# Rework of the output-product phases: weight and activation block pairing, phase boundaries, deferred evacuation, and small-tile allocation

A Trainium2 kernel in Tile, reviewed for correctness before it was run.

## The reference

~~~python
import jax, jax.numpy as jnp
from jax import lax
import numpy as np
D_MODEL = 2048
BATCH = 1
SEQ = 512
DEPTH = 2
CHUNK = 64
N_A_LAYERS = DEPTH // 2
N_B_LAYERS = DEPTH - N_A_LAYERS
HG_KDIM = 128
HG_HEADS = D_MODEL // HG_KDIM
HG_VDIM = D_MODEL // HG_HEADS
HG_FDIM = HG_HEADS * HG_KDIM
HG_BLOCK = CHUNK // 4
FOX_HDIM = 128
FOX_HEADS = D_MODEL // FOX_HDIM
Q_BLOCK = 128
FORGET_BIAS_INIT = 2.0
EPS = 1e-6
kernel_name = "hgrn2_fox_yoco_streaming_trunk"
def rmsnorm(x, w):
    xf = x.astype(jnp.float32)
    y = xf * lax.rsqrt(jnp.mean(xf * xf, axis=-1, keepdims=True) + EPS)
    return (y * w.astype(jnp.float32)).astype(x.dtype)
def head_rmsnorm(x, w):
    xf = x.astype(jnp.float32)
    return xf * lax.rsqrt(jnp.mean(xf * xf, axis=-1, keepdims=True) + EPS) * w.astype(jnp.float32)
def hgrn2_chunkwise(q, k, v, g):
    B, H, T, dk = q.shape
    dv = v.shape[-1]
    n = T // HG_BLOCK
    def to_blocks(a):
        return jnp.moveaxis(a.reshape(B, H, n, HG_BLOCK, a.shape[-1]), 2, 0)
    mask = jnp.tril(jnp.ones((HG_BLOCK, HG_BLOCK), dtype=bool))[:, :, None]
    def step(S, blk):
        qc, kc, vc, gc = blk
        b = jnp.cumsum(gc, axis=-2)
        diff = b[..., :, None, :] - b[..., None, :, :]
        decay = jnp.exp(jnp.where(mask, diff, -jnp.inf))
        A = jnp.einsum('bhtd,bhsd,bhtsd->bhts', qc, kc, decay)
        o = (jnp.einsum('bhts,bhse->bhte', A, vc)
             + jnp.einsum('bhtd,bhde->bhte', qc * jnp.exp(b), S))
        b_last = b[..., -1:, :]
        S = (jnp.exp(b_last[..., 0, :])[..., None] * S
             + jnp.einsum('bhsd,bhse->bhde', kc * jnp.exp(b_last - b), vc))
        return S, o
    S0 = jnp.zeros((B, H, dk, dv), jnp.float32)
    _, o = lax.scan(step, S0, (to_blocks(q), to_blocks(k), to_blocks(v), to_blocks(g)))
    return jnp.moveaxis(o, 0, 2).reshape(B, H, T, dv)
def hgrn2_layer(x, norm_w, w_in, lb, out_norm_w, w_out):
    B, T, _ = x.shape
    h = rmsnorm(x, norm_w)
    proj = h @ w_in
    q = proj[..., :HG_FDIM]
    fz = proj[..., HG_FDIM:2 * HG_FDIM]
    i = proj[..., 2 * HG_FDIM:2 * HG_FDIM + D_MODEL]
    gate = proj[..., 2 * HG_FDIM + D_MODEL:]
    heads_k = lambda a: a.reshape(B, T, HG_HEADS, HG_KDIM).astype(jnp.float32).transpose(0, 2, 1, 3)
    q, fz = heads_k(q), heads_k(fz)
    i = i.reshape(B, T, HG_HEADS, HG_VDIM).astype(jnp.float32).transpose(0, 2, 1, 3)
    lb = lb.reshape(HG_HEADS, 1, HG_KDIM)
    log_f = jnp.logaddexp(jnp.log(lb), jnp.log1p(-lb) + jax.nn.log_sigmoid(fz))
    k = (1.0 - lb) * jax.nn.sigmoid(-fz)
    o = hgrn2_chunkwise(q, k, i, log_f)
    o = head_rmsnorm(o.transpose(0, 2, 1, 3), out_norm_w.reshape(HG_HEADS, HG_VDIM))
    o = o.reshape(B, T, D_MODEL) * jax.nn.silu(gate.astype(jnp.float32))
    return x + (o.astype(x.dtype) @ w_out)
def shared_kv(x, norm_w, w_kvf, f_bias, k_norm_w):
    B, T, _ = x.shape
    h = rmsnorm(x, norm_w)
    kvf = h @ w_kvf
    k = kvf[..., :D_MODEL].reshape(B, T, FOX_HEADS, FOX_HDIM)
    v = kvf[..., D_MODEL:2 * D_MODEL].reshape(B, T, FOX_HEADS, FOX_HDIM)
    fz = kvf[..., 2 * D_MODEL:].astype(jnp.float32) + f_bias.astype(jnp.float32)
    k = head_rmsnorm(k, k_norm_w).transpose(0, 2, 1, 3)
    v = v.astype(jnp.float32).transpose(0, 2, 1, 3)
    F = jnp.cumsum(jax.nn.log_sigmoid(fz), axis=1).transpose(0, 2, 1)
    return k, v, F
def forgetting_attention(q, k, v, F):
    T = q.shape[2]
    scale = FOX_HDIM ** -0.5
    local = jnp.arange(Q_BLOCK)
    outs = []
    for blk in range(T // Q_BLOCK):
        q0 = blk * Q_BLOCK
        kend = q0 + Q_BLOCK
        s = (jnp.einsum('bhqd,bhkd->bhqk', q[:, :, q0:kend], k[:, :, :kend]) * scale
             + F[:, :, q0:kend, None] - F[:, :, None, :kend])
        causal = (q0 + local)[:, None] >= jnp.arange(kend)[None, :]
        p = jax.nn.softmax(jnp.where(causal, s, -jnp.inf), axis=-1)
        outs.append(jnp.einsum('bhqk,bhkd->bhqd', p, v[:, :, :kend]))
    return jnp.concatenate(outs, axis=2)
def fox_layer(x, norm_w, w_in, q_norm_w, out_norm_w, w_out, k, v, F):
    B, T, _ = x.shape
    h = rmsnorm(x, norm_w)
    proj = h @ w_in
    q = proj[..., :D_MODEL].reshape(B, T, FOX_HEADS, FOX_HDIM)
    gate = proj[..., D_MODEL:]
    q = head_rmsnorm(q, q_norm_w).transpose(0, 2, 1, 3)
    o = forgetting_attention(q, k, v, F)
    o = head_rmsnorm(o.transpose(0, 2, 1, 3), out_norm_w.reshape(FOX_HEADS, FOX_HDIM))
    o = o.reshape(B, T, D_MODEL) * jax.nn.silu(gate.astype(jnp.float32))
    return x + (o.astype(x.dtype) @ w_out)
def setup_inputs(seed: int = 0) -> dict:
    key = jax.random.key(seed)
    ks = jax.random.split(key, 16)
    D = D_MODEL
    s = D ** -0.5
    nrm = jax.random.normal
    return {
        "x": nrm(ks[0], (BATCH, SEQ, D), jnp.float32),
        "a_norm_w": 1.0 + 0.02 * nrm(ks[1], (N_A_LAYERS, D), jnp.float32),
        "a_w_in": s * nrm(ks[2], (N_A_LAYERS, D, 2 * HG_FDIM + 2 * D), jnp.float32),
        "a_lb_logits": 0.1 * nrm(ks[3], (N_A_LAYERS, HG_FDIM), jnp.float32),
        "a_out_norm_w": 1.0 + 0.02 * nrm(ks[4], (N_A_LAYERS, D), jnp.float32),
        "a_w_out": s * nrm(ks[5], (N_A_LAYERS, D, D), jnp.float32),
        "kv_norm_w": 1.0 + 0.02 * nrm(ks[6], (D,), jnp.float32),
        "kv_w": s * nrm(ks[7], (D, 2 * D + FOX_HEADS), jnp.float32),
        "kv_f_bias": FORGET_BIAS_INIT + 0.1 * nrm(ks[8], (FOX_HEADS,), jnp.float32),
        "k_norm_w": 1.0 + 0.02 * nrm(ks[9], (FOX_HDIM,), jnp.float32),
        "b_norm_w": 1.0 + 0.02 * nrm(ks[10], (N_B_LAYERS, D), jnp.float32),
        "b_w_in": s * nrm(ks[11], (N_B_LAYERS, D, 2 * D), jnp.float32),
        "b_q_norm_w": 1.0 + 0.02 * nrm(ks[12], (N_B_LAYERS, FOX_HDIM), jnp.float32),
        "b_out_norm_w": 1.0 + 0.02 * nrm(ks[13], (N_B_LAYERS, D), jnp.float32),
        "b_w_out": s * nrm(ks[14], (N_B_LAYERS, D, D), jnp.float32),
    }
def reference(x, a_norm_w, a_w_in, a_lb_logits, a_out_norm_w, a_w_out,
              kv_norm_w, kv_w, kv_f_bias, k_norm_w,
              b_norm_w, b_w_in, b_q_norm_w, b_out_norm_w, b_w_out):
    lb_all = jnp.cumsum(jax.nn.softmax(a_lb_logits.astype(jnp.float32), axis=0), axis=0)
    lb_all = lb_all - lb_all[0:1]
    k = v = F = None
    for layer in range(DEPTH):
        if layer < N_A_LAYERS:
            x = hgrn2_layer(x, a_norm_w[layer], a_w_in[layer], lb_all[layer],
                            a_out_norm_w[layer], a_w_out[layer])
        else:
            if layer == N_A_LAYERS:
                k, v, F = shared_kv(x, kv_norm_w, kv_w, kv_f_bias, k_norm_w)
            j = layer - N_A_LAYERS
            x = fox_layer(x, b_norm_w[j], b_w_in[j], b_q_norm_w[j], b_out_norm_w[j],
                          b_w_out[j], k, v, F)
    return x
_drawn_inputs = setup_inputs
def setup_inputs(seed=0):
    import zlib
    import numpy as np
    out = dict(_drawn_inputs(seed))
    spreads = {}
    factors = {'a_out_norm_w': 4.596,
     'kv_norm_w': 4.797,
     'kv_f_bias': 2.848,
     'k_norm_w': 7.198,
     'b_norm_w': 4.87,
     'b_q_norm_w': 8.0,
     'b_out_norm_w': 6.08}
    for name, (base, spread) in spreads.items():
        noise = np.random.default_rng([zlib.crc32(name.encode()), seed]).standard_normal(out[name].shape)
        drawn = base * np.exp(spread * noise) if base else spread * noise
        out[name] = __import__('jax').numpy.asarray(drawn.astype(out[name].dtype))
    for name, factor in factors.items():
        out[name] = (out[name] * factor).astype(out[name].dtype)
    return out
~~~

## The kernel before

This version passed the check below.

~~~python
from contextlib import ExitStack
import concourse.bass as bass
import concourse.tile as tile
from concourse import mybir
from concourse.masks import make_identity
from concourse._compat import with_exitstack
F32 = mybir.dt.float32
F32R = mybir.dt.float32r
U8 = mybir.dt.uint8
AF = mybir.ActivationFunctionType
ALU = mybir.AluOpType
AX = mybir.AxisListType
P = 128
T = 512
D = 2048
KT = 16
H = 16
NW = 4
EPS = 1e-6
NEG = -1e30
ACT_SET_LN_EXP = 6
RATE_A, RATE_B = 2, 1
AOFF = (0, 512, 1024, 896)
@with_exitstack
def hgrn2_fox(ctx, tc, io):
    nc = tc.nc
    V, S, G, PE = nc.vector, nc.scalar, nc.gpsimd, nc.tensor
    cp = ctx.enter_context(tc.tile_pool(name="cp", bufs=1))
    sb = ctx.enter_context(tc.tile_pool(name="sb", bufs=1))
    ps = ctx.enter_context(tc.tile_pool(name="ps", bufs=1, space=bass.MemoryType.PSUM))
    cur = {}
    dr = ctx.enter_context(tc.tile_pool(name="dr", bufs=1, space=bass.MemoryType.DRAM))
    uid = [0]
    def nt(tag, shape, bufs, dt=F32, pool=None):
        uid[0] += 1
        return (pool or sb).tile(list(shape), dt, tag=tag, name=f"{tag}_{uid[0]}", bufs=bufs)
    def const(tag, shape, dt=F32):
        return cp.tile(list(shape), dt, tag=tag, name=tag)
    def view(t, offset, dims):
        return bass.AP(t.tensor, t.offset + offset, [t.ap[0], *dims])
    def rd(t):
        return t.bitcast(F32)
    def tmp():
        return mt("t", (P, T), 4)
    def bank():
        return nt("mx", (P, T), 4, pool=ps)
    def mt(tag, shape, bufs=1, dt=F32):
        return nt(tag, shape, bufs, dt, cur["sb"])
    def phase(name):
        if cur:
            cur["ctx"].close()
        cur["ctx"] = c = ExitStack()
        cur["quick"] = name[0] == "o"
        cur["sb"] = c.enter_context(tc.tile_pool(name=f"sb{name}", bufs=1, reuse_waits="tile"))
    phase("a")
    tasks = []
    turn, due = [0], [0.0]
    reached = set()
    def pump(n):
        while n > 0 and tasks:
            two = len(tasks) > 1 and ("half", tasks[0][0]) in reached
            turn[0] = (turn[0] + 1) % 2 if two else 0
            try:
                next(tasks[turn[0]][1])
                n -= 1
            except StopIteration:
                tasks.pop(turn[0])
                turn[0] = 0
    def flush():
        while tasks:
            pump(1000)
    def need(*what):
        while what[1] >= 0 and what not in reached:
            assert tasks
            pump(1)
    eps = const("eps", (P, 1))
    G.memset(eps, EPS)
    ones_f = tmp()
    G.memset(ones_f[:, :P], 1.0)
    ones = const("ones", (P, P), F32R)
    V.tensor_copy(ones, ones_f[:, :P])
    ident = const("ident", (P, P))
    make_identity(nc, ident)
    vec = {}
    def load_vec(name, eng=nc.sync):
        ap = io[name]
        t = const(f"v_{name}", ap.shape)
        eng.dma_start(t, ap)
        vec[name] = t
    load_vec("a_norm_w", S)
    def w_tiles(shape):
        n = 2 if cur["quick"] else 3
        return mt("wh", shape, n, F32R), mt("wl", shape, n, F32R)
    def w_split(r, kt, scales):
        h, l = w_tiles((P, T))
        if scales is None:
            split(r, h, l)
        else:
            n = T // len(scales)
            for i, w in enumerate(scales):
                c = slice(i * n, (i + 1) * n)
                S.activation(h[:, c], r[:, c], AF.Copy, scale=w[:, kt : kt + 1])
                V.scalar_tensor_tensor(
                    l[:, c], r[:, c], w[:, kt : kt + 1], rd(h)[:, c], op0=ALU.mult, op1=ALU.subtract
                )
        return h, l
    def w_sums(r):
        m = mt("wm", (P, 2, 4, P), 2)
        V.tensor_add(m[:, :, 0:2, :], r[:, :, 2:4, :], view(r, 0, [[4 * P, 2], [0, 2], [1, P]]))
        V.tensor_add(m[:, :, 2, :], m[:, :, 0, :], r[:, :, 3, :])
        V.tensor_add(m[:, :, 3, :], m[:, :, 2, :], r[:, :, 1, :])
        return m
    def w_split_quick(r, m):
        h, l = w_tiles((P, 2, 7, P))
        split(r[:, :, 1:4, :], h[:, :, 0:3, :], l[:, :, 0:3, :])
        split(m, h[:, :, 3:7, :], l[:, :, 3:7, :])
        return [(h[:, i, :, :], l[:, i, :, :]) for i in range(2)]
    class Chunks:
        def __init__(self):
            self.todo = []
            self.raw = []
            self.parts = []
        def add(self, ap, scales):
            for k in range(KT // 2):
                self.todo.append((ap[k], False, scales, 2 * k))
        def add_quick(self, ap):
            for k in range(KT // 4):
                self.todo.append((ap[k], True, None, 0))
        def load(self):
            if not self.todo:
                return
            ap, quick, scales, kt = self.todo.pop(0)
            r = nt("wr", (P, 2 * T), 2)
            nc.sync.dma_start(r, ap)
            if quick:
                self.raw.append((lambda r=r.rearrange("p (a b c) -> p a b c", a=2, c=P): w_split_quick(r, w_sums(r)), 2))
            else:
                for i in range(2):
                    self.raw.append((lambda v=r[:, i * T : (i + 1) * T], k=kt + i: [w_split(v, k, scales)], 1))
        def split(self):
            if self.raw:
                fn, _ = self.raw.pop(0)
                self.parts.extend(fn())
        def take(self):
            if not self.parts:
                self.split()
            return self.parts.pop(0)
    wts = Chunks()
    Xh, Xl = [None] * KT, [None] * KT
    def new_x(kt):
        Xh[kt] = nt(f"xh{kt}", (P, T), 1, F32R)
        Xl[kt] = nt(f"xl{kt}", (P, T), 1, F32R)
        return Xh[kt], Xl[kt]
    def group(evac, token_major=False, rate=3, before=None):
        banks = [nt(f"gm{j}", (P, T), 1, pool=ps) for j in range(4)]
        for kt in range(KT):
            if kt % 2 == 0:
                wts.load()
            if before:
                before(kt)
            if not wts.parts:
                wts.split()
            h, l = wts.take()
            if not wts.parts:
                wts.split()
            for j in range(4):
                c = slice(j * P, (j + 1) * P)
                f, e = kt == 0, kt == KT - 1
                if token_major:
                    xh, xl = Xh[kt][:, c], Xl[kt][:, c]
                    PE.matmul(banks[j], xh, h, start=f, stop=False)
                    PE.matmul(banks[j], xh, l, start=False, stop=False)
                    PE.matmul(banks[j], xl, h, start=False, stop=e)
                else:
                    PE.matmul(banks[j], h[:, c], Xh[kt], start=f, stop=False)
                    PE.matmul(banks[j], h[:, c], Xl[kt], start=False, stop=False)
                    PE.matmul(banks[j], l[:, c], Xh[kt], start=False, stop=e)
                if e:
                    evac(j, banks[j])
            due[0] += rate
            pump(int(due[0]))
            due[0] %= 1
    TN = 256
    def quick_prep(p, y):
        kt = p + KT // 2
        b11, b12, b21, b22 = y[p][:, :TN], y[p][:, TN:], y[kt][:, :TN], y[kt][:, TN:]
        m = mt("tm", (P, 4, TN), 1)
        V.tensor_sub(m[:, 0, :], b12, b11)
        G.tensor_sub(m[:, 2, :], b12, b22)
        V.tensor_sub(m[:, 1, :], b22, m[:, 0, :])
        V.tensor_sub(m[:, 3, :], b21, m[:, 1, :])
        th = mt(f"th{p}", (P, 3, TN), 1, F32R)
        tl = mt(f"tl{p}", (P, 3, TN), 1, F32R)
        split(m[:, 0, :], Xh[p][:, TN:], Xl[p][:, TN:])
        split(m[:, 1:4, :], th, tl)
        return th, tl
    def quick(banks, prep, evac, before=None):
        half = lambda i: banks[i // 2][:, (i % 2) * TN : (i % 2 + 1) * TN]
        for p in range(KT // 2):
            if p % 2 == 0:
                wts.load()
            if before:
                before(p)
            if not wts.parts:
                wts.split()
            h, l = wts.take()
            if not wts.parts:
                wts.split()
            th, tl = prep[p]
            kt = p + KT // 2
            lo, hi = slice(0, TN), slice(TN, T)
            f, e = p == 0, p == KT // 2 - 1
            for i, (a, xh, xl) in enumerate((
                (2, Xh[p][:, lo], Xl[p][:, lo]),
                (5, th[:, 0, :], tl[:, 0, :]),
                (1, th[:, 2, :], tl[:, 2, :]),
                (3, Xh[p][:, hi], Xl[p][:, hi]),
                (0, Xh[kt][:, lo], Xl[kt][:, lo]),
                (6, Xh[kt][:, hi], Xl[kt][:, hi]),
                (4, th[:, 1, :], tl[:, 1, :]),
            )):
                o = half(i)
                PE.matmul(o, h[:, a, :], xh, start=f and i % 2 == 0, stop=False)
                PE.matmul(o, h[:, a, :], xl, start=False, stop=False)
                PE.matmul(o, l[:, a, :], xh, start=False, stop=e and (i % 2 == 1 or i == 6))
        evac(*banks)
    def quick_sum(r1, r2, o1, o2, p16, p45, p23, p7):
        e = tmp()
        u = tmp()[:, :TN]
        S.copy(e, p16)
        V.tensor_sub(u, e[:, :TN], e[:, TN:])
        V.tensor_sub(e[:, TN:], u, p45[:, TN:])
        V.tensor_sub(u, p7[:, :TN], u)
        V.tensor_add(e, p23, e)
        d = tmp()
        V.tensor_add(
            d.rearrange("p (a c) -> p a c", a=2), p45.rearrange("p (a c) -> p a c", a=2), view(u, 0, [[0, 2], [1, TN]])
        )
        V.tensor_add(o1, e, r1)
        V.tensor_add(o2, d, r2)
    def quick_groups(y, residual, evac):
        prep = [quick_prep(p, y) for p in range(4)]
        def run():
            for u in range(6):
                k = 4 + 2 * u
                r = [residual(k), residual(k + 1)]
                banks = [nt(f"gm{j}", (P, T), 1, pool=ps) if u % 2 == 0 else bank() for j in range(4)]
                quick(
                    banks, prep, lambda *p, k=k, r=r: evac(k, r, p),
                    before=(lambda p: p < 4 and prep.append(quick_prep(4 + p, y))) if u == 0 else None,
                )
        return run
    def sum_parts(x, out_bank):
        half = P // 2
        s = x
        hl = mt("sl", (P, T), 2, F32R)
        V.tensor_add(s[:half], x[:half], x[half:])
        V.tensor_copy(hl[:half], s[:half])
        V.tensor_sub(hl[half:], s[:half], rd(hl)[:half])
        PE.matmul(out_bank, ones, hl, start=True, stop=True)
    def rsqrt_mean(out, sums, n):
        S.activation(out, sums, AF.Ln, scale=1.0 / n, bias=eps)
        S.activation(out, out, AF.Exp, scale=-0.5)
    class Norm:
        def __init__(self):
            self.acc = nt("rstd", (P, T), 1)
            self.n = 0
        def add(self, x):
            if self.n == 0:
                S.activation(self.acc, x, AF.Square)
            else:
                q = nt("z", (P, T), 4)
                S.activation(q, x, AF.Square)
                G.tensor_add(self.acc, self.acc, q)
            self.n += 1
        def finish(self):
            b = bank()
            sum_parts(self.acc, b)
            self.row = nt("rstd", (P, T), 1)
            rsqrt_mean(self.row, b, D)
            b2 = bank()
            for w in range(NW):
                PE.transpose(b2[:, w * P : (w + 1) * P], self.row[:, w * P : (w + 1) * P], ident)
            self.col = nt("rstdc", (P, NW, 1), 1)
            V.tensor_copy(self.col, b2.rearrange("p (w c) -> p w c", c=P)[:, :, 0:1])
    def log_sigmoid(out, z, l):
        S.activation(l, z, AF.Abs)
        S.activation(l, l, AF.Exp, scale=-1.0)
        S.activation(l, l, AF.Ln, bias=1.0)
        V.scalar_tensor_tensor(out, z, 0.0, l, op0=ALU.min, op1=ALU.subtract)
    Y = [None] * H
    def gate_evac(norm, h0):
        def evac(j, bk):
            h = h0 + j
            new = Y[h] is None
            if new:
                Y[h] = nt(f"y{h}", (P, T), 1)
            z = Y[h] if new else nt("z", (P, T), 4)
            V.tensor_mul(z, bk, norm.row)
            l = tmp()
            log_sigmoid(l, z, l)
            S.activation(l, l, AF.Exp)
            G.tensor_mul(z, z, l)
            if not new:
                V.tensor_mul(Y[h], Y[h], z)
        return evac
    def out_norm(h, o_bank, w):
        o = tmp()
        S.copy(o, o_bank)
        q = tmp()
        S.activation(q, o, AF.Square)
        b = bank()
        sum_parts(q, b)
        r = q
        rsqrt_mean(r, b, P)
        if Y[h] is None:
            Y[h] = nt(f"y{h}", (P, T), 1)
            V.scalar_tensor_tensor(Y[h], o, w[:, h : h + 1], r, op0=ALU.mult, op1=ALU.mult)
        else:
            V.scalar_tensor_tensor(o, o, w[:, h : h + 1], r, op0=ALU.mult, op1=ALU.mult)
            V.tensor_mul(Y[h], Y[h], o)
    VV = [None] * H
    def v_evac(norm, h0):
        def evac(j, bk):
            if j == 0:
                need("done", h0 - 3)
                for h in range(h0, h0 + 4):
                    VV[h] = mt("v", (P, NW, P), 6)
            for i in range(4):
                S.activation(VV[h0 + i][:, j, :], bk[:, i * P : (i + 1) * P], AF.Copy, scale=norm.col[:, j, :])
        return evac
    def attend(h, ah, al):
        vh = mt("vh", (P, NW, P), 1, F32R)
        vl = mt("vl", (P, NW, P), 1, F32R)
        split(VV[h], vh, vl)
        o = bank()
        for w in range(NW):
            a = slice(AOFF[w], AOFF[w] + T - w * P)
            t = slice(w * P, T)
            PE.matmul(o[:, t], vh[:, w, :], ah[:, a], start=w == 0, stop=False)
            PE.matmul(o[:, t], vh[:, w, :], al[:, a], start=False, stop=False)
            PE.matmul(o[:, t], vl[:, w, :], ah[:, a], start=False, stop=w == NW - 1)
        return o
    def split(src, h, l):
        S.copy(h, src)
        return V.tensor_sub(l, src, rd(h))
    norm0 = Norm()
    wv, wqf, wg = io["wa_v"], io["wa_qf"], io["wa_g"]
    order_a = "q0 v0 q1 q2 v1 q3 g0 q4 v2 q5 q6 v3 q7 g1 g2 g3".split()
    for name in order_a:
        wts.add({"q": wqf, "v": wv, "g": wg}[name[0]][int(name[1])], None)
    wts.add(io["wa_o"][0], None)
    for g in range(6):
        wts.add_quick(io["wa_q"][g])
    xs = []
    def fetch_x():
        kt = len(xs)
        if kt < KT:
            xs.append(nt(f"y{kt}", (P, T), 1))
            nc.sync.dma_start(xs[kt], io["x"][kt])
    for kt in range(2):
        fetch_x()
    wts.load()
    fetch_x()
    fetch_x()
    def load_x(kt):
        fetch_x()
        x = xs[kt]
        h, l = new_x(kt)
        w = vec["a_norm_w"][:, kt : kt + 1]
        S.activation(h, x, AF.Copy, scale=w)
        V.scalar_tensor_tensor(l, x, w, rd(h), op0=ALU.mult, op1=ALU.subtract)
        norm0.add(x)
        if 2 <= kt < 2 + len(setup):
            setup[kt - 2]()
        if kt == KT - 1:
            norm0.finish()
    setup = []
    for n in ("lb", "a_out_norm_w", "kv_norm_w", "b_norm_w", "b_out_norm_w", "k_norm_w", "q_norm_w", "f_bias"):
        load_vec(n)
    lb = const("lbv", (P, H))
    one_m = const("one_m", (P, H))
    log_lb = const("log_lb", (P, H))
    log_1m = const("log_1m", (P, H))
    diff = const("diff", (P, H))
    def lower_bounds():
        lbl = vec["lb"]
        V.tensor_sub(lb, lbl, lbl)
        S.activation(lb, lb, AF.Exp)
        V.reciprocal(one_m, lb)
        V.tensor_mul(lb, lb, one_m)
        V.tensor_sub(lb, lb, lb)
        S.activation(log_1m, lb, AF.Ln, scale=-1.0, bias=1.0)
        V.tensor_scalar(out=log_lb, in0=lb, scalar1=2.0**-60, scalar2=None, op0=ALU.max)
        S.activation(log_lb, log_lb, AF.Ln)
        V.tensor_scalar(out=one_m, in0=lb, scalar1=0.0, scalar2=NEG, op0=ALU.is_le, op1=ALU.mult)
        V.tensor_add(log_lb, log_lb, one_m)
        V.tensor_sub(diff, log_1m, log_lb)
    setup.append(lower_bounds)
    def mask(name, m, d, q0):
        n = 4 - q0
        g = P // (4 * m)
        u = const(name, (P, g * n * m), U8)
        def make():
            f = tmp()
            fv = f[:, : g * n * m].rearrange("p (g q r) -> p g q r", g=g, q=n)
            G.memset(f[:, : g * n * m], 1.0)
            G.affine_select(
                out=fv, in_=fv, pattern=[[-4 * m, g], [-m, n], [0, m]], compare_op=ALU.is_ge,
                fill=0.0, base=m * (d - q0), channel_multiplier=1,
            )
            G.affine_select(
                out=fv, in_=fv, pattern=[[4 * m, g], [m, n], [0, m]], compare_op=ALU.is_ge,
                fill=0.0, base=m * (q0 - d) + m - 1, channel_multiplier=-1,
            )
            V.tensor_copy(u, f[:, : g * n * m])
        setup.append(make)
        return u
    masks = {(1, 0): mask("m1_0", 1, 0, 0)}
    for m in (1, 4, 16):
        for d in (1, 2, 3):
            masks[m, d] = mask(f"m{m}_{d}", m, d, d)
    ats = [const(f"at{i}", (P, NW, P)) for i in range(2)]
    setup.append(lambda: [V.memset(t, 0.0) for t in ats])
    QA, KA, GA = [None] * H, [None] * H, [None] * H
    def qf_evac(h0):
        def evac(j, bk):
            h = h0 + j // 2
            need("qk", h - 3)
            need("g", h - 2)
            if j % 2 == 0:
                QA[h] = mt("q", (P, T), 3)
                V.tensor_mul(QA[h], bk, norm0.row)
                return
            z = nt("z", (P, T), 4)
            V.tensor_mul(z, bk, norm0.row)
            ls, l = tmp(), tmp()
            log_sigmoid(ls, z, l)
            V.scalar_tensor_tensor(l, z, 0.0, l, op0=ALU.max, op1=ALU.add)
            KA[h] = mt("k", (P, T), 3)
            b1 = log_1m[:, h : h + 1]
            S.activation(KA[h], l, AF.Exp, scale=-1.0, bias=b1)
            S.activation(l, ls, AF.Abs, bias=diff[:, h : h + 1])
            S.activation(l, l, AF.Exp, scale=-1.0)
            S.activation(l, l, AF.Ln, bias=1.0)
            V.tensor_scalar(
                out=ls, in0=ls, scalar1=b1, scalar2=log_lb[:, h : h + 1], op0=ALU.add, op1=ALU.max
            )
            GA[h] = mt("g", (P, T), 2)
            G.tensor_add(GA[h], ls, l)
        return evac
    def put_scores(at, lv, w0, nwin, col, width, m, d, q0):
        mk = masks[m, d]
        n = (4 - q0) * m
        g = P // (4 * m)
        out = view(at, w0 * P + q0 * m, [[P, nwin], [4 * m, g], [1, n]])
        data = view(lv, col, [[width, nwin], [n, g], [1, n]])
        mv = view(mk, 0, [[0, nwin], [n, g], [1, n]])
        V.copy_predicated(out, mv, data)
    def win_scores(lv, base, w, kh, kl, mh, ml, n):
        c = slice(w * P, (w + 1) * P)
        PE.matmul(lv[:, base : base + n], kh[:, c], mh, start=True, stop=False)
        PE.matmul(lv[:, base : base + n], kh[:, c], ml, start=False, stop=False)
        PE.matmul(lv[:, base : base + n], kl[:, c], mh, start=False, stop=True)
    def k_tiles():
        return mt("kh", (P, T), 2, F32R), mt("kl", (P, T), 2, F32R)
    def k_split(h, k):
        kh, kl = k_tiles()
        split(k, kh, kl)
        return kh, kl
    def m_tiles(h):
        return mt("mh", (P, 768), 2, F32R), mt("ml", (P, 768), 2, F32R)
    def lv_bank():
        return bank()
    def mix_a(h):
        q, k, g = QA[h], KA[h], GA[h]
        at = ats[h % 2]
        b = h % 2
        e = mt("e", (P, 4, T))
        t1 = mt(f"t1{b}", (P, 3, P))
        e3 = view(e, 3 * T + 3, [[4, P]])
        G.tensor_add(e[:, 1, 1:], g[:, 1:], g[:, :-1])
        G.tensor_add(e[:, 2, 2:], e[:, 1, 2:], g[:, :-2])
        G.tensor_add(t1[:, 0, :], view(e, 2 * T + 3, [[4, P]]), view(g, 0, [[4, P]]))
        S.activation(e[:, 0, :], g, AF.Exp)
        S.activation(e[:, 1, 1:], e[:, 1, 1:], AF.Exp)
        S.activation(e[:, 2, 2:], e[:, 2, 2:], AF.Exp)
        S.activation(e3, t1[:, 0, :], AF.Exp)
        reached.add(("g", h))
        yield
        kh, kl = k_split(h, k)
        pr = mt("pr", (P, NW, 192), 1)
        for d, c0 in ((1, 0), (2, 96), (3, 160)):
            n = 4 - d
            V.tensor_mul(
                view(pr, c0, [[192, NW], [n, 32], [1, n]]),
                view(q, d, [[P, NW], [4, 32], [1, n]]),
                view(e, (d - 1) * T + d, [[P, NW], [4, 32], [1, n]]),
            )
        yield
        for w0 in (0, 2):
            mh, ml = m_tiles(h)
            for dst, src, step, n in ((0, q, P, P), (P, pr, 192, 192)):
                d = [[320, 2], [1, n]]
                split(view(src, w0 * step, [[step, 2], [1, n]]), view(mh, dst, d), view(ml, dst, d))
            if w0:
                V.tensor_mul(
                    view(q, 0, [[4, P], [1, 4]]),
                    view(q, 0, [[4, P], [1, 4]]),
                    view(e, 0, [[4, P], [T + 1, 4]]),
                )
                V.tensor_mul(
                    view(k, 0, [[4, P], [1, 3]]),
                    view(k, 0, [[4, P], [1, 3]]),
                    view(e, 2 * T + 3, [[4, P], [-T, 3]]),
                )
            yield
            for i in range(2):
                lv = lv_bank()
                c = slice(i * 320, (i + 1) * 320)
                win_scores(lv, 0, w0 + i, kh, kl, mh[:, c], ml[:, c], 320)
                for d, c0 in ((0, 0), (1, P), (2, P + 96), (3, P + 160)):
                    put_scores(at, lv, w0 + i, 1, c0, T, 1, d, d)
                yield
        n = P
        tt = t1
        for m in (4, 16):
            nxt = mt(f"tn{m}{b}", (P, 3, n // 4))
            G.memset(tt[:, 1:3, 0:2], 0.0)
            G.tensor_add(tt[:, 1, 1:], tt[:, 0, 1:], tt[:, 0, :-1])
            G.tensor_add(tt[:, 2, 2:], tt[:, 1, 2:], tt[:, 0, :-2])
            G.tensor_add(nxt[:, 0, :], view(tt, 2 * n + 3, [[4, n // 4]]), view(tt, 0, [[4, n // 4]]))
            ex = tt
            S.activation(ex, tt, AF.Exp)
            kh, kl = k_split(h, k)
            gr = T // (4 * m)
            gw = P // (4 * m)
            pr = mt("pr", (P, NW, 96), 1)
            for p in (2, 3):
                V.tensor_mul(
                    view(pr, (p - 2) * m, [[96, NW], [2 * m, gw], [1, m]]),
                    view(q, p * m, [[P, NW], [4 * m, gw], [1, m]]),
                    view(ex, p - 1, [[4 * gw, NW], [4, gw], [0, m]]),
                )
            V.tensor_mul(
                view(pr, 64, [[96, NW], [m, gw], [1, m]]),
                view(q, 3 * m, [[P, NW], [4 * m, gw], [1, m]]),
                view(ex, n + 2, [[4 * gw, NW], [4, gw], [0, m]]),
            )
            yield
            mh, ml = m_tiles(h)
            d = [[192, NW], [3 * m, gw], [1, 3 * m]]
            split(view(q, m, [[P, NW], [4 * m, gw], [1, 3 * m]]), view(mh, 0, d), view(ml, 0, d))
            d = [[192, NW], [1, 96]]
            split(pr, view(mh, 96, d), view(ml, 96, d))
            qv = view(q, m, [[4 * m, gr], [m, 3], [1, m]])
            V.tensor_mul(qv, qv, view(ex, 0, [[4, gr], [n + 1, 3], [0, m]]))
            kv = view(k, 0, [[4 * m, gr], [m, 3], [1, m]])
            V.tensor_mul(kv, kv, view(ex, 2 * n + 3, [[4, gr], [-n, 3], [0, m]]))
            yield
            for w0 in (0, 2):
                lv = lv_bank()
                for w in (w0, w0 + 1):
                    c = slice(w * 192, (w + 1) * 192)
                    win_scores(lv, (w - w0) * 192, w, kh, kl, mh[:, c], ml[:, c], 192)
                for d, c0 in ((1, 0), (2, 96), (3, 160)):
                    put_scores(at, lv, w0, 2, c0, 192, m, d, d)
                yield
            tt, n = nxt, n // 4
        q64 = view(q, 64, [[P, NW], [1, 64]])
        k64 = view(k, 0, [[P, NW], [1, 64]])
        d = [[64, NW], [1, 64]]
        kh, kl = k_tiles()
        split(k64, view(kh, 0, d), view(kl, 0, d))
        mh, ml = m_tiles(h)
        split(q64, view(mh, 0, d), view(ml, 0, d))
        e8 = mt(f"e8{b}", (P, 8))
        S.activation(e8, tt[:, 0, :], AF.Exp)
        V.tensor_mul(q64, q64, view(e8, 0, [[2, 4], [0, 64]]))
        V.tensor_mul(k64, k64, view(e8, 1, [[2, 4], [0, 64]]))
        tw = mt(f"tw{b}", (P, 4))
        ew = mt(f"ew{b}", (P, 4))
        G.tensor_add(tw[:, 0:3], view(tt, 0, [[2, 3]]), view(tt, 1, [[2, 3]]))
        G.tensor_add(tw[:, 3:4], tw[:, 1:2], tw[:, 2:3])
        S.activation(ew, tw, AF.Exp)
        yield
        lv = lv_bank()
        for w in range(2):
            c = slice(w * P, (w + 1) * P)
            win_scores(lv, w * P, w, kh, kl, mh[:, c], ml[:, c], P)
        for i in range(2):
            V.tensor_copy(
                view(at, i * P + 64, [[2 * P, 2], [1, 64]])[0:64],
                view(lv, i * 64, [[P, 2], [1, 64]])[i * 64 : (i + 1) * 64],
            )
        yield
        kh, kl = k_split(h, k)
        mh, ml = m_tiles(h)
        d = [[384, 2], [1, P]]
        split(q[:, P : 3 * P].rearrange("p (a c) -> p a c", c=P), view(mh, 0, d), view(ml, 0, d))
        split(q[:, 3 * P :], mh[:, 640:768], ml[:, 640:768])
        pr = mt("pr", (P, 3, P), 1)
        for i, (w, j) in enumerate(((2, 1), (3, 3), (3, 2))):
            V.tensor_scalar(
                out=pr[:, i, :], in0=q[:, w * P : (w + 1) * P], scalar1=ew[:, j : j + 1], scalar2=None, op0=ALU.mult
            )
        split(pr[:, 0:2, :].rearrange("p a c -> p (a c)"), mh[:, 128:384], ml[:, 128:384])
        split(pr[:, 2, :], mh[:, 512:640], ml[:, 512:640])
        reached.update((("qk", h), ("half", h)))
        yield
        while VV[h] is None:
            yield
        ah = mt("ah", (P, 1280), 1, F32R)
        al = mt("al", (P, 1280), 1, F32R)
        for w in range(NW):
            c = slice(AOFF[w], AOFF[w] + P)
            split(at[:, w, :], ah[:, c], al[:, c])
        for part in (((0, 0, 384), (2, 384, 128)), ((1, 0, 256),)):
            lv = lv_bank()
            for w, base, n in part:
                c = slice((0, 384, 640)[w], (0, 384, 640)[w] + n)
                win_scores(lv, base, w, kh, kl, mh[:, c], ml[:, c], n)
            for w, b0, n in part:
                c = slice(AOFF[w] + P, AOFF[w] + P + n)
                split(lv[:, b0 : b0 + n], ah[:, c], al[:, c])
        o = attend(h, ah, al)
        out_norm(h, o, vec["a_out_norm_w"])
        reached.add(("done", h))
        yield
    for name in order_a:
        kind, i = name[0], int(name[1])
        before = load_x if name == order_a[0] else None
        if kind == "q":
            group(qf_evac(2 * i), before=before, rate=RATE_A)
            tasks.append((2 * i, mix_a(2 * i)))
            tasks.append((2 * i + 1, mix_a(2 * i + 1)))
        elif kind == "v":
            group(v_evac(norm0, 4 * i), token_major=True, rate=RATE_A)
        else:
            group(gate_evac(norm0, 4 * i), rate=RATE_A)
    Yd = [None] * KT
    def y_split(kt):
        need("done", kt)
        h, l = new_x(kt)
        split(Y[kt], h, l)
        Yd[kt], Y[kt] = Y[kt], None
    xr_d = io["x"]
    x1_d = [dr.tile([P, T], F32, tag=f"x1d{kt}", name=f"x1d{kt}") for kt in range(KT)]
    norm1 = Norm()
    X1 = [None] * KT
    order_b = "q0 v0 q1 q2 v1 g0 q3 q4 v2 g1 q5 q6 v3 q7 g2 g3".split()
    nb, nk = vec["b_norm_w"], vec["kv_norm_w"]
    for name in order_b:
        ap = io[{"q": "wb_qk", "v": "wb_v", "g": "wb_g"}[name[0]]][int(name[1])]
        wts.add(ap, {"q": (nb, nk), "v": (nk,), "g": (nb,)}[name[0]])
    wts.add(io["wb_o"][0], None)
    for g in range(6):
        wts.add_quick(io["wb_q"][g])
    def res_a(kt):
        r = nt("z", (P, T), 4)
        nc.sync.dma_start(r, xr_d[kt])
        return r
    def x1_done(kt):
        nc.sync.dma_start(x1_d[kt], X1[kt])
        norm1.add(X1[kt])
    def out_a_evac():
        res = [res_a(j) for j in range(4)]
        def evac(j, bk):
            X1[j] = nt(f"y{j}", (P, T), 1)
            V.tensor_add(X1[j], bk, res[j])
            x1_done(j)
        return evac
    def quick_a(k, r, p):
        for kt in (k, k + 1):
            X1[kt] = nt(f"y{kt}", (P, T), 1)
        quick_sum(*r, X1[k], X1[k + 1], *p)
        x1_done(k)
        x1_done(k + 1)
    def out_product(evac0, residual, evac, rate, name):
        rest = []
        def before(kt):
            y_split(kt)
            if kt == KT - 1:
                flush()
                phase(name)
                rest.append(quick_groups(Yd, residual, evac))
        group(evac0, before=before, rate=rate)
        rest[0]()
    out_product(out_a_evac(), res_a, quick_a, RATE_A, "oa")
    phase("b")
    def x1_split(kt):
        h, l = new_x(kt)
        split(X1[kt], h, l)
        X1[kt] = None
        if kt == KT - 1:
            norm1.finish()
    wf = mt("t", (P, KT, H), 4)
    nc.sync.dma_start(wf, io["wb_f"])
    wfs = mt("wfs", (P, KT, 48), 1, F32R)
    V.memset(wfs.bitcast(F32), 0.0)
    V.tensor_mul(wf, wf, view(nk, 0, [[1, KT], [0, H]]))
    V.tensor_copy(wfs[:, :, 0:H], wf)
    V.tensor_sub(wfs[:, :, 32 : 32 + H], wf, rd(wfs)[:, :, 0:H])
    f_d = dr.tile([H, T], F32, tag="fd", name="fd")
    def forget():
        b = bank()
        for kt in range(KT):
            PE.matmul(b[0:48], wfs[:, kt, :], Xh[kt], start=kt == 0, stop=False)
            PE.matmul(b[0:48], wfs[:, kt, :], Xl[kt], start=False, stop=kt == KT - 1)
        z = nt("z", (P, T), 4)
        S.copy(z[0:H], b[32 : 32 + H])
        V.tensor_add(z[0:H], z[0:H], b[0:H])
        V.tensor_mul(z[0:H], z[0:H], norm1.row[0:H])
        V.tensor_scalar(out=z[0:H], in0=z[0:H], scalar1=vec["f_bias"], scalar2=None, op0=ALU.add)
        l = tmp()
        log_sigmoid(l[0:H], z[0:H], l[0:H])
        f = tmp()
        V.tensor_tensor_scan(f[0:H], l[0:H], l[0:H], initial=0.0, op0=ALU.add, op1=ALU.bypass)
        nc.sync.dma_start(f_d, f[0:H])
    QB, KB = [None] * H, [None] * H
    def qk_evac(h0):
        def evac(j, bk):
            h = h0 + j % 2
            need("qk", h - 3)
            t = mt("q" if j < 2 else "k", (P, T), 3)
            (QB if j < 2 else KB)[h] = t
            V.tensor_mul(t, bk, norm1.row)
        return evac
    def head_norm(z, w, th, tl):
        q = tmp()
        S.activation(q, z, AF.Square)
        b = bank()
        sum_parts(q, b)
        r = q
        rsqrt_mean(r, b, P)
        V.scalar_tensor_tensor(z, z, w, r, op0=ALU.mult, op1=ALU.mult)
        h = mt(th, (P, T), 1, F32R)
        l = mt(tl, (P, T), 1, F32R)
        split(z, h, l)
        return h, l
    SCALE = P**-0.5
    def mix_b(h):
        b = h % 2
        fb = mt("fb", (P, T), 2)
        nc.sync.dma_start(fb, f_d[h : h + 1, :].to_broadcast([P, T]))
        qh, ql = head_norm(QB[h], vec["q_norm_w"], f"qh{b}", f"ql{b}")
        yield
        kh, kl = head_norm(KB[h], vec["k_norm_w"], f"kh{b}", f"kl{b}")
        reached.add(("qk", h))
        yield
        ah = mt(f"ah{b}", (P, 1280), 1, F32R)
        al = mt(f"al{b}", (P, 1280), 1, F32R)
        def probs(w):
            n = (w + 1) * P
            c = slice(w * P, n)
            bk = bank()
            PE.matmul(bk[:, :n], qh[:, c], kh[:, :n], start=True, stop=False)
            PE.matmul(bk[:, :n], qh[:, c], kl[:, :n], start=False, stop=False)
            PE.matmul(bk[:, :n], ql[:, c], kh[:, :n], start=False, stop=True)
            s = mt("s", (P, T), 3)
            V.scalar_tensor_tensor(s[:, :n], bk[:, :n], SCALE, fb[:, :n], op0=ALU.mult, op1=ALU.subtract)
            G.affine_select(
                out=s[:, c], in_=s[:, c], pattern=[[-1, P]], compare_op=ALU.is_ge, fill=NEG, base=0,
                channel_multiplier=1,
            )
            mx = mt("smx", (P, 1), 3)
            V.tensor_reduce(out=mx, in_=s[:, :n], axis=AX.X, op=ALU.max, negate=True)
            sm = mt("ssm", (P, 1), 3)
            S.activation(s[:, :n], s[:, :n], AF.Exp, bias=mx, accum_out=sm)
            rs = mt("srs", (P, 1), 3)
            V.reciprocal(rs, sm)
            V.tensor_scalar(out=s[:, :n], in0=s[:, :n], scalar1=rs, scalar2=None, op0=ALU.mult)
            return s
        def turned(w, s):
            pt = bank()
            for k in range(w + 1):
                PE.transpose(pt[:, k * P : (k + 1) * P], s[:, k * P : (k + 1) * P], ident)
            m = min(w + 1, 3)
            d = [[384, m], [1, P]]
            split(view(pt, 0, [[P, m], [1, P]]), view(ah, w * P, d), view(al, w * P, d))
            if w == 3:
                d = slice(AOFF[3], AOFF[3] + P)
                split(pt[:, 384:512], ah[:, d], al[:, d])
        last = None
        for w in range(NW):
            s = probs(w)
            yield
            if w:
                turned(w - 1, last)
                yield
            if w == 1:
                reached.add(("half", h))
            last = s
        turned(3, last)
        yield
        while VV[h] is None:
            yield
        o = attend(h, ah, al)
        out_norm(h, o, vec["b_out_norm_w"])
        reached.add(("done", h))
        yield
    reached.clear()
    VV[:] = [None] * H
    first = True
    for name in order_b:
        kind, i = name[0], int(name[1])
        if kind == "q":
            group(qk_evac(2 * i), before=x1_split if first else None, rate=RATE_B)
            if first:
                forget()
            first = False
            tasks.append((2 * i, mix_b(2 * i)))
            tasks.append((2 * i + 1, mix_b(2 * i + 1)))
        elif kind == "v":
            group(v_evac(norm1, 4 * i), token_major=True, rate=RATE_B)
        else:
            group(gate_evac(norm1, 4 * i), rate=RATE_B)
    def res_b(kt):
        r = nt("z", (P, T), 4)
        nc.sync.dma_start(r, x1_d[kt])
        return r
    def out_b_evac():
        res = [res_b(j) for j in range(4)]
        def evac(j, bk):
            V.tensor_add(res[j], bk, res[j])
            nc.sync.dma_start(io["out"][j], res[j])
        return evac
    def quick_b(k, r, p):
        quick_sum(*r, *r, *p)
        for i in range(2):
            nc.sync.dma_start(io["out"][k + i], r[i])
    out_product(out_b_evac(), res_b, quick_b, RATE_B, "ob")
    cur["ctx"].close()
def kernel(**inputs):
    import numpy as np
    import concourse.bacc as bacc
    from concourse.bass_utils import run_bass_kernel_spmd
    a = {k: np.asarray(v) for k, v in inputs.items()}
    def tiled(w):
        n = w.shape[1] // T
        b = w.reshape(KT // 2, 2, P, n, T).transpose(3, 0, 2, 1, 4)
        return np.ascontiguousarray(b.reshape(n, KT // 2, P, 2 * T))
    def quarters(w):
        n = w.shape[1] // 256
        b = w.reshape(2, 8, P, n, 2, P).transpose(3, 1, 2, 0, 4, 5)
        b = np.stack([b[:, :, :, i, j] for i, j in ((0, 1), (1, 0), (1, 1), (0, 0))], 3)
        b = b.reshape(n, 4, 2, P, T).transpose(0, 1, 3, 2, 4)
        return np.ascontiguousarray(b.reshape(n, 4, P, 2 * T))
    def pairs(w1, w2, by_head):
        s = np.stack([w1.reshape(D, H // 2, 2, P), w2.reshape(D, H // 2, 2, P)], 0)
        s = s.transpose((1, 2, 3, 0, 4) if by_head else (1, 2, 0, 3, 4))
        return tiled(s.reshape(D, 2 * D))
    def cols(v):
        return np.ascontiguousarray(v.reshape(-1, P).T)
    w_in, kv_w, b_in = a["a_w_in"][0], a["kv_w"], a["b_w_in"][0]
    arrays = {
        "x": np.ascontiguousarray(a["x"][0].T).reshape(KT, P, T),
        "wa_qf": pairs(w_in[:, :D], w_in[:, D : 2 * D], True),
        "wa_v": tiled(w_in[:, 2 * D : 3 * D]),
        "wa_g": tiled(w_in[:, 3 * D :]),
        "wa_o": tiled(a["a_w_out"][0][:, :T]),
        "wa_q": quarters(a["a_w_out"][0][:, T:]),
        "wb_qk": pairs(b_in[:, :D], kv_w[:, :D], False),
        "wb_v": tiled(kv_w[:, D : 2 * D]),
        "wb_f": np.ascontiguousarray(kv_w[:, 2 * D :].reshape(KT, P, H).transpose(1, 0, 2)),
        "wb_g": tiled(b_in[:, D:]),
        "wb_o": tiled(a["b_w_out"][0][:, :T]),
        "wb_q": quarters(a["b_w_out"][0][:, T:]),
        "a_norm_w": cols(a["a_norm_w"]),
        "lb": cols(a["a_lb_logits"]),
        "a_out_norm_w": cols(a["a_out_norm_w"]),
        "kv_norm_w": cols(a["kv_norm_w"]),
        "b_norm_w": cols(a["b_norm_w"]),
        "b_out_norm_w": cols(a["b_out_norm_w"]),
        "k_norm_w": cols(a["k_norm_w"]),
        "q_norm_w": cols(a["b_q_norm_w"]),
        "f_bias": a["kv_f_bias"].reshape(H, 1),
    }
    arrays = {f"in_{k}": np.ascontiguousarray(v) for k, v in arrays.items()}
    nc = bacc.Bacc("TRN2", target_bir_lowering=False, num_devices=1, dynamic_dma_scratch_size=1024)
    io = {
        k[3:]: nc.dram_tensor(k, v.shape, mybir.dt.from_np(v.dtype), kind="ExternalInput").ap()
        for k, v in arrays.items()
    }
    io["out"] = nc.dram_tensor("out_t", (KT, P, T), F32, kind="ExternalOutput").ap()
    nc.scalar.add_instruction(
        mybir.InstLoadActFuncSet(
            name=nc.get_next_instruction_name(),
            act_func_set_id=ACT_SET_LN_EXP,
            engine=mybir.EngineType.Activation,
            ins=[],
            outs=[],
        )
    )
    with tile.TileContext(nc, schedule_with_timeline_sim=True) as tc:
        hgrn2_fox(tc, io)
    r = run_bass_kernel_spmd(nc, [arrays], core_ids=[0])
    out = r.results[0]["out_t"]
    return np.ascontiguousarray(out.reshape(D, T).T)[None]
~~~

## The change

The seven-product output projection now pairs adjacent K tiles (2p, 2p+1) instead of tiles p and p+8. Each pair's operands can then be prepared while the ordinary first output group is still running. The phase pool is switched before that group, and a `hold` flag stops weight splits from being made in a pool that is about to close. The last quick group of layer A is evacuated inside the first group of layer B, so the tensor engine does not wait for it. Small tiles are padded to 64 bytes per partition, and the norm column moves to the constant pool.

~~~diff
--- before.py
+++ after.py
@@ -1,4 +1,5 @@
+import math
 from contextlib import ExitStack
 import concourse.bass as bass
 import concourse.tile as tile
 from concourse import mybir
@@ -32,11 +33,18 @@
     dr = ctx.enter_context(tc.tile_pool(name="dr", bufs=1, space=bass.MemoryType.DRAM))
     uid = [0]
     def nt(tag, shape, bufs, dt=F32, pool=None):
         uid[0] += 1
-        return (pool or sb).tile(list(shape), dt, tag=tag, name=f"{tag}_{uid[0]}", bufs=bufs)
+        return padded(pool or sb, shape, dt, tag, f"{tag}_{uid[0]}", bufs)
+    def padded(pool, shape, dt, tag, name, bufs=1):
+        n = math.prod(shape[1:])
+        unit = 64 if dt == U8 else 16
+        if n % unit == 0:
+            return pool.tile(list(shape), dt, tag=tag, name=name, bufs=bufs)
+        t = pool.tile([shape[0], -(-n // unit) * unit], dt, tag=tag, name=name, bufs=bufs)[:, :n]
+        return t.rearrange("p (a b) -> p a b", b=shape[2]) if len(shape) == 3 else t
     def const(tag, shape, dt=F32):
-        return cp.tile(list(shape), dt, tag=tag, name=tag)
+        return padded(cp, shape, dt, tag, tag)
     def view(t, offset, dims):
         return bass.AP(t.tensor, t.offset + offset, [t.ap[0], *dims])
     def rd(t):
         return t.bitcast(F32)
@@ -150,9 +158,9 @@
     def new_x(kt):
         Xh[kt] = nt(f"xh{kt}", (P, T), 1, F32R)
         Xl[kt] = nt(f"xl{kt}", (P, T), 1, F32R)
         return Xh[kt], Xl[kt]
-    def group(evac, token_major=False, rate=3, before=None):
+    def group(evac, token_major=False, rate=3, before=None, hold=False):
         banks = [nt(f"gm{j}", (P, T), 1, pool=ps) for j in range(4)]
         for kt in range(KT):
             if kt % 2 == 0:
                 wts.load()
@@ -160,9 +168,9 @@
                 before(kt)
             if not wts.parts:
                 wts.split()
             h, l = wts.take()
-            if not wts.parts:
+            if not (wts.parts or hold and kt == KT - 1):
                 wts.split()
             for j in range(4):
                 c = slice(j * P, (j + 1) * P)
                 f, e = kt == 0, kt == KT - 1
@@ -181,50 +189,48 @@
             pump(int(due[0]))
             due[0] %= 1
     TN = 256
     def quick_prep(p, y):
-        kt = p + KT // 2
-        b11, b12, b21, b22 = y[p][:, :TN], y[p][:, TN:], y[kt][:, :TN], y[kt][:, TN:]
+        k1, k2 = 2 * p, 2 * p + 1
+        b11, b12, b21, b22 = y[k1][:, :TN], y[k1][:, TN:], y[k2][:, :TN], y[k2][:, TN:]
         m = mt("tm", (P, 4, TN), 1)
         V.tensor_sub(m[:, 0, :], b12, b11)
         G.tensor_sub(m[:, 2, :], b12, b22)
         V.tensor_sub(m[:, 1, :], b22, m[:, 0, :])
         V.tensor_sub(m[:, 3, :], b21, m[:, 1, :])
         th = mt(f"th{p}", (P, 3, TN), 1, F32R)
         tl = mt(f"tl{p}", (P, 3, TN), 1, F32R)
-        split(m[:, 0, :], Xh[p][:, TN:], Xl[p][:, TN:])
+        split(m[:, 0, :], Xh[k1][:, TN:], Xl[k1][:, TN:])
         split(m[:, 1:4, :], th, tl)
         return th, tl
-    def quick(banks, prep, evac, before=None):
+    def quick(banks, prep, evac, hold):
         half = lambda i: banks[i // 2][:, (i % 2) * TN : (i % 2 + 1) * TN]
         for p in range(KT // 2):
             if p % 2 == 0:
                 wts.load()
-            if before:
-                before(p)
             if not wts.parts:
                 wts.split()
             h, l = wts.take()
-            if not wts.parts:
+            if not (wts.parts or hold and p == KT // 2 - 1):
                 wts.split()
             th, tl = prep[p]
-            kt = p + KT // 2
+            k1, k2 = 2 * p, 2 * p + 1
             lo, hi = slice(0, TN), slice(TN, T)
             f, e = p == 0, p == KT // 2 - 1
             for i, (a, xh, xl) in enumerate((
-                (2, Xh[p][:, lo], Xl[p][:, lo]),
+                (2, Xh[k1][:, lo], Xl[k1][:, lo]),
                 (5, th[:, 0, :], tl[:, 0, :]),
                 (1, th[:, 2, :], tl[:, 2, :]),
-                (3, Xh[p][:, hi], Xl[p][:, hi]),
-                (0, Xh[kt][:, lo], Xl[kt][:, lo]),
-                (6, Xh[kt][:, hi], Xl[kt][:, hi]),
+                (3, Xh[k1][:, hi], Xl[k1][:, hi]),
+                (0, Xh[k2][:, lo], Xl[k2][:, lo]),
+                (6, Xh[k2][:, hi], Xl[k2][:, hi]),
                 (4, th[:, 1, :], tl[:, 1, :]),
             )):
                 o = half(i)
                 PE.matmul(o, h[:, a, :], xh, start=f and i % 2 == 0, stop=False)
                 PE.matmul(o, h[:, a, :], xl, start=False, stop=False)
                 PE.matmul(o, l[:, a, :], xh, start=False, stop=e and (i % 2 == 1 or i == 6))
-        evac(*banks)
+        return lambda: evac(*banks)
     def quick_sum(r1, r2, o1, o2, p16, p45, p23, p7):
         e = tmp()
         u = tmp()[:, :TN]
         S.copy(e, p16)
@@ -237,20 +243,17 @@
             d.rearrange("p (a c) -> p a c", a=2), p45.rearrange("p (a c) -> p a c", a=2), view(u, 0, [[0, 2], [1, TN]])
         )
         V.tensor_add(o1, e, r1)
         V.tensor_add(o2, d, r2)
-    def quick_groups(y, residual, evac):
-        prep = [quick_prep(p, y) for p in range(4)]
-        def run():
-            for u in range(6):
-                k = 4 + 2 * u
-                r = [residual(k), residual(k + 1)]
-                banks = [nt(f"gm{j}", (P, T), 1, pool=ps) if u % 2 == 0 else bank() for j in range(4)]
-                quick(
-                    banks, prep, lambda *p, k=k, r=r: evac(k, r, p),
-                    before=(lambda p: p < 4 and prep.append(quick_prep(4 + p, y))) if u == 0 else None,
-                )
-        return run
+    def quick_groups(prep, residual, evac, hold):
+        for u in range(6):
+            k = 4 + 2 * u
+            r = [residual(k), residual(k + 1)]
+            banks = [nt(f"gm{j}", (P, T), 1, pool=ps) if u % 2 == 0 else bank() for j in range(4)]
+            end = quick(banks, prep, lambda *p, k=k, r=r: evac(k, r, p), hold and u == 5)
+            if u < 5:
+                end()
+        return end
     def sum_parts(x, out_bank):
         half = P // 2
         s = x
         hl = mt("sl", (P, T), 2, F32R)
@@ -280,9 +283,9 @@
             rsqrt_mean(self.row, b, D)
             b2 = bank()
             for w in range(NW):
                 PE.transpose(b2[:, w * P : (w + 1) * P], self.row[:, w * P : (w + 1) * P], ident)
-            self.col = nt("rstdc", (P, NW, 1), 1)
+            self.col = nt("rstdc", (P, NW, 1), 1, pool=cp)
             V.tensor_copy(self.col, b2.rearrange("p (w c) -> p w c", c=P)[:, :, 0:1])
     def log_sigmoid(out, z, l):
         S.activation(l, z, AF.Abs)
         S.activation(l, l, AF.Exp, scale=-1.0)
@@ -636,9 +639,9 @@
             tasks.append((2 * i + 1, mix_a(2 * i + 1)))
         elif kind == "v":
             group(v_evac(norm0, 4 * i), token_major=True, rate=RATE_A)
         else:
-            group(gate_evac(norm0, 4 * i), rate=RATE_A)
+            group(gate_evac(norm0, 4 * i), rate=RATE_A, hold=name == order_a[-1])
     Yd = [None] * KT
     def y_split(kt):
         need("done", kt)
         h, l = new_x(kt)
@@ -675,33 +678,38 @@
             X1[kt] = nt(f"y{kt}", (P, T), 1)
         quick_sum(*r, X1[k], X1[k + 1], *p)
         x1_done(k)
         x1_done(k + 1)
-    def out_product(evac0, residual, evac, rate, name):
-        rest = []
+    def out_product(evac0, residual, evac, name, hold):
+        flush()
+        phase(name)
+        prep = []
         def before(kt):
             y_split(kt)
-            if kt == KT - 1:
-                flush()
-                phase(name)
-                rest.append(quick_groups(Yd, residual, evac))
-        group(evac0, before=before, rate=rate)
-        rest[0]()
-    out_product(out_a_evac(), res_a, quick_a, RATE_A, "oa")
+            if kt % 2:
+                prep.append(quick_prep(kt // 2, Yd))
+        group(evac0, before=before)
+        return quick_groups(prep, residual, evac, hold)
+    last_a = out_product(out_a_evac(), res_a, quick_a, "oa", True)
     phase("b")
     def x1_split(kt):
+        if kt == 2:
+            last_a()
+        if kt == 6:
+            forget_weights()
         h, l = new_x(kt)
         split(X1[kt], h, l)
         X1[kt] = None
         if kt == KT - 1:
             norm1.finish()
-    wf = mt("t", (P, KT, H), 4)
-    nc.sync.dma_start(wf, io["wb_f"])
     wfs = mt("wfs", (P, KT, 48), 1, F32R)
-    V.memset(wfs.bitcast(F32), 0.0)
-    V.tensor_mul(wf, wf, view(nk, 0, [[1, KT], [0, H]]))
-    V.tensor_copy(wfs[:, :, 0:H], wf)
-    V.tensor_sub(wfs[:, :, 32 : 32 + H], wf, rd(wfs)[:, :, 0:H])
+    def forget_weights():
+        wf = mt("t", (P, KT, H), 4)
+        nc.sync.dma_start(wf, io["wb_f"])
+        V.memset(wfs.bitcast(F32), 0.0)
+        V.tensor_mul(wf, wf, view(nk, 0, [[1, KT], [0, H]]))
+        V.tensor_copy(wfs[:, :, 0:H], wf)
+        V.tensor_sub(wfs[:, :, 32 : 32 + H], wf, rd(wfs)[:, :, 0:H])
     f_d = dr.tile([H, T], F32, tag="fd", name="fd")
     def forget():
         b = bank()
         for kt in range(KT):
@@ -813,9 +821,9 @@
             tasks.append((2 * i + 1, mix_b(2 * i + 1)))
         elif kind == "v":
             group(v_evac(norm1, 4 * i), token_major=True, rate=RATE_B)
         else:
-            group(gate_evac(norm1, 4 * i), rate=RATE_B)
+            group(gate_evac(norm1, 4 * i), rate=RATE_B, hold=name == order_b[-1])
     def res_b(kt):
         r = nt("z", (P, T), 4)
         nc.sync.dma_start(r, x1_d[kt])
         return r
@@ -828,9 +836,9 @@
     def quick_b(k, r, p):
         quick_sum(*r, *r, *p)
         for i in range(2):
             nc.sync.dma_start(io["out"][k + i], r[i])
-    out_product(out_b_evac(), res_b, quick_b, RATE_B, "ob")
+    out_product(out_b_evac(), res_b, quick_b, "ob", False)()
     cur["ctx"].close()
 def kernel(**inputs):
     import numpy as np
     import concourse.bacc as bacc
@@ -841,9 +849,9 @@
         b = w.reshape(KT // 2, 2, P, n, T).transpose(3, 0, 2, 1, 4)
         return np.ascontiguousarray(b.reshape(n, KT // 2, P, 2 * T))
     def quarters(w):
         n = w.shape[1] // 256
-        b = w.reshape(2, 8, P, n, 2, P).transpose(3, 1, 2, 0, 4, 5)
+        b = w.reshape(8, 2, P, n, 2, P).transpose(3, 0, 2, 1, 4, 5)
         b = np.stack([b[:, :, :, i, j] for i, j in ((0, 1), (1, 0), (1, 1), (0, 0))], 3)
         b = b.reshape(n, 4, 2, P, T).transpose(0, 1, 3, 2, 4)
         return np.ascontiguousarray(b.reshape(n, 4, P, 2 * T))
     def pairs(w1, w2, by_head):
~~~

## The check

The check is the build for the chip, then a run in the instruction-level simulator with its race detector on. The run must end, and the outputs must be finite and agree with the reference within bounds. The ways it can end:

A. it passes
B. a data race: two accesses to the same memory (SBUF, PSUM or DRAM) that nothing orders, a PSUM bank conflict among them
C. a semaphore race: a wait that different increments can meet, or an increment or clear that is not ordered with a wait and can change what the wait sees
D. deadlock or hang: instructions wait on each other for ever, whether the build finds the cycle, the simulator stops, or the run times out
E. NaN or inf turns up in an output or on the way
F. wrong values: finite, but they differ from the reference by more than the check allows
G. a read of memory that was never written or still holds another tile's data, or an access out of bounds
H. the build refuses the kernel: no space, an operand or instruction that the hardware rules do not allow, or a check of the builder such as low-precision accumulation
I. the chip stops the program with an error

## The review, before the run

**K pairing.** The host now uses `w.reshape(8, 2, P, n, 2, P).transpose(3, 0, 2, 1, 4, 5)`, which gives (n, pair, P, parity, column half, P). Pair p with parity 0 or 1 is K tile 2p or 2p+1. This matches `k1, k2 = 2 * p, 2 * p + 1` in both `quick_prep` and `quick`. The algebra holds for any equal split of K, and the stack order of the quarters is unchanged.

**Overwriting Xh while the first group runs.** `quick_prep` writes `Xh[k1][:, TN:]`, and the ordinary group needs the whole of every `Xh[kt]`. It runs at odd kt with k1 = kt-1, whose matmuls were traced one iteration earlier. `Xh[kt]` itself is not overwritten. Tile orders the write after those reads. `prep` is appended in order p = 0..7.

**Reuse of y slots.** `X1[j] = nt(f"y{j}")` comes at the evacuation of kt = 15, after `before(15)` has made the last `quick_prep`. All readers of `Yd` are therefore earlier. X1[14] and X1[15] are made in `last_a()` at kt = 2 and split at kt = 14 and 15. `norm1.finish()` at kt = 15 sees all 16 additions.

**PSUM.** There are four `gm` banks and four `mx` banks. u = 5 takes all four `mx` banks and keeps them until `last_a()`. Between those points only the q0 group's `gm` banks are used. u = 4 has already been evacuated from them, and no task is queued. The next `bank()` is in `norm1.finish()`, so there is no slot cycle.

**z slots (4).** `out_a_evac()` takes four before `flush()`, and `mix_a` allocates no z. u = 5 holds two residuals, which leaves two for `norm1.add`. In layer B, `out_b_evac()` does the same, and `mix_b` allocates no z either.

**Weight pipeline.** With `hold`, parts are empty and raw holds two halves of one chunk at the end of a group. The next `wts.load()` brings the second chunk into `wr` (2 slots), and the older chunk there is already split. The order of parts is unchanged. In u = 5, p = 7 takes the last part and holds, so nothing from pool "oa" is used after `phase("b")`. The deferred evacuation touches only PSUM, z, y, rstd, the `x1_d` DRAM tiles and `tmp()` of phase b.

**Mixed sizes under one tag.** In "oa", `wh` is first (P,T) and then (P,2,7,P). A tag is sized to its largest tile. The old phase b already went from small to large under tag `t` (`wf`, then `tmp()`).

**Padded tiles.** `view` takes `t.tensor`, `t.offset` and `t.ap[0]`, so the row step stays right on a slice. The old code already did this with `u = tmp()[:, :TN]`. (P,4,1) and (P,3,8) rearrange correctly. The pad bytes are never read.

**`forget_weights`.** `wfs` is written at kt = 6 of the first group and read by `forget()` after it. The closures exist before they are called.

**SBUF space.** This deserves the least trust.
- Constants come to about 7,040 B per partition.
- `sb` is 116,736 B: xh/xl 65,536, y 32,768, wr 8,192, z 8,192 and rstd 2,048.
- Phase a is about 103,808 B, phase oa 98,304 B and phase b 104,000 B, nine `smx/ssm/srs` tiles of 64 B included.
- The worst total is about 227,776 B. If the 1,024 B of scratch comes off each partition's 224 KiB, 228,352 B remain.
- That leaves about 576 B. The padding costs roughly 640 B over the old version, if small tiles were rounded to 32 B there. It is tight but fits, unless hidden constants take more.

**Numerics.** Pairing other K tiles changes only rounding, and the high/low splits are as before.

**Phase change.** `flush()` drains all tasks before the pool closes, so `need("done", kt)` is already met. No access to the new pool feeds work in the old one, so the address-reuse waits cannot form a cycle.

Chances: A 84%, B 2%, C 1%, D 3%, E 1%, F 3%, G 2%, H 4%, I 0%.

Forecast: A

## The result

The version passed the check. It also gave the right result on a Trainium2 chip.

## Why

The version passed the check and gave the right result on the chip. The old version passed the check too. No run with a single part left out is shown, so every slip below is reasoned from the code and not run.

**Host and kernel agree on the pairs.** The host now splits K with `w.reshape(8, 2, P, n, 2, P).transpose(3, 0, 2, 1, 4, 5)`, so pair p holds K tiles 2p and 2p+1. `quick_prep` and `quick` both use `k1, k2 = 2 * p, 2 * p + 1`. The stack order of the quarters is unchanged, and so are the product indices in `quick`. Had the host kept the split p and p+8, activations would have met other tiles' weights, giving finite wrong values.

**The in-place write comes after its readers.** `quick_prep` overwrites `Xh[k1][:, TN:]` and `Xl[k1][:, TN:]`, while the ordinary group needs those tiles whole. `before` calls it only at odd kt, through `if kt % 2:`, so k1 is kt-1. The matmuls of kt-1 were issued in the preceding trip, and Tile orders the write after those reads. The tile about to be used, k2 = kt, is left whole. Overwriting half of k2 at that point would have fed differences to the first output group.

**The y slots are reused only after the last preparation.** `X1[j] = nt(f"y{j}", (P, T), 1)` runs in the evacuation at kt = 15. `before(15)` has by then made prep 7, so all readers of `Yd` stand earlier in code order.

**No weight tile crosses a pool boundary.** At kt = 15 of g3, `take` empties `wts.parts`, and `hold` stops the next split. `wts.raw` keeps the two halves of one chunk in `wr`, which belongs to the long-lived `sb` pool. The next group's load fills the second `wr` slot. In u = 5 the quick parts run 2, 1, then 2, 1, and p = 7 takes the last one. `hold and p == KT // 2 - 1` leaves the first layer-B chunk unsplit. Without `hold`, its `wh` and `wl` would sit in a pool closed before their matmuls.

**The deferred evacuation closes no cycle.** u = 5 is odd, so it holds the four `mx` banks until `last_a()` at kt = 2. The q0 group uses the `gm` banks, and u = 4's evacuation, which frees them, is earlier in code order. No task is queued, because `flush()` has run. The next `bank()` is in `norm1.finish()` at kt = 15, after `last_a()`. Were `finish` reached with those banks still held, it would wait for a bank that only later code frees. `last_a()` also makes X1[14] and X1[15] and adds them to the norm well before `x1_split` needs them. Its `tmp()` calls run after `phase("b")`, so they draw on the open pool.

**The z slots suffice.** u = 5 holds two of the four residual slots, leaving two for `norm1.add`. `out_a_evac()` takes four before `flush()`, but neither `mix_a` nor `mix_b` allocates a z tile.

**Padding keeps layouts.** `padded` slices to `[:, :n]` and rearranges three-dimensional tiles. `view` uses `t.ap[0]`, so the wider row step carries through, for example in a 96-byte mask padded to 128. Pad bytes are not read.

**Not settled.** The pass shows that SBUF space suffices, not by how much. Nothing shown gives a run time, so whether the rework makes the kernel faster is open.

## On a chip

The Trainium skill's PSUM page says data and has_written bits persist from earlier kernels, but in the code each bank's first matmul in a group starts with `start=True`, which clears the bits for both halves used by `quick`. The chip run gave the right result; its speed is not shown.

## The review in hindsight

The forecast was right. Two steps decided it. The first was following `quick_prep` to "k1 = kt-1, whose matmuls were traced one iteration earlier". The second was placing the held `mx` banks: "Between those points only the q0 group's `gm` banks are used", with the next `bank()` in `norm1.finish()`. Those closed the overwrite and slot-cycle suspicions by code order.

The least certain part is the SBUF paragraph, as the review itself says. The sum of about 227,776 B can be redone from the tile shapes. The margin of "about 576 B" rests on assumptions about how scratch is charged and that hidden constants are nil. The pass confirms that the kernel fits and does not confirm that figure. The PSUM paragraph counted banks but did not mention that `quick` puts two accumulation groups in one bank. That scheme is unchanged by the edit and sound by the rule on clearing bits.

## What to carry to other kernels

When work moves across a pool or phase boundary, list each tile made ahead of time and check which pool it comes from and whether its last reader stands before the close. When an evacuation is deferred and its banks hold every slot of their PSUM tag, find the next allocation from that tag and make sure the evacuation stands before it in code order. When an operand is overwritten in place, find the trip of its last reader. When a block pairing changes, check the host layout and every kernel index together.
